# A change to a kernel

A Trainium2 kernel in Tile for eight cores. Each change is traced through the code before it is run; then its result is given, and at the end why.

## The inputs

From the reference program:

~~~python
D_MODEL = 1024
BATCH = 1
SEQ = 128
DEPTH = 1
DEC_BATCH = 1
DEC_SEQ = 512
PAST_LEN = 256
GRID_W = 64
POS_BASE = 10000.0
EPS = 1e-6
HG_HEADS = 4
HG_DK = 128
HG_DV = 128
HG_WIDTH = HG_HEADS * HG_DV
HG_CHUNK = 16
SG_GROUPS = 4
SG_WIDTH = 512
SG_GROUP_DIM = SG_WIDTH // SG_GROUPS
SG_CHUNK = 128
POOL_WINDOWS = (2, 4, 8, 16)
POOL_WIDTH = 512
POOL_GROUP_DIM = POOL_WIDTH // len(POOL_WINDOWS)
N_BRANCH = 3
IN_COLS = 5 * HG_WIDTH + 2 * SG_WIDTH + POOL_WIDTH + N_BRANCH * D_MODEL
D_FF = 2816
CONV_WIDTH = 3
N_MOD = 6
kernel_name = "hybrid_hgrn2_sgmlp_pool_diffusion_step"
_drawn_inputs = setup_float32
def setup_float32(seed: int = 0) -> dict:
    key = jax.random.key(0)
    ks = jax.random.split(key, 32)
    f32 = jnp.float32
    nrm = lambda k, shape, s: jax.random.normal(k, shape, f32) * s
    D = D_MODEL
    return {
        'x_prompt': nrm(ks[0], (BATCH, SEQ, D), 1.0),
        'x_sample': nrm(ks[1], (DEC_BATCH, DEC_SEQ, D), 1.0),
        'c': nrm(ks[2], (DEC_BATCH, D), 1.0),
        'state_hgrn': nrm(ks[3], (DEC_BATCH, DEPTH, 2, HG_HEADS, HG_DK, HG_DV), 0.5),
        'c_ctx': nrm(ks[4], (D,), 1.0),
        'norm_mix': 1.0 + nrm(ks[5], (DEPTH, D), 0.05),
        'norm_ffn': 1.0 + nrm(ks[6], (DEPTH, D), 0.05),
        'w_ada': nrm(ks[7], (DEPTH, D, N_MOD * D), 0.5 * D ** -0.5),
        'b_ada': nrm(ks[8], (DEPTH, N_MOD * D), 0.02),
        'w_in': nrm(ks[9], (DEPTH, D, IN_COLS), D ** -0.5),
        'lb_logits': nrm(ks[10], (DEPTH, 2, HG_WIDTH), 0.5),
        'hg_norm': 1.0 + nrm(ks[11], (DEPTH, HG_DV), 0.05),
        'w_branch_hg': nrm(ks[12], (DEPTH, HG_WIDTH, D), HG_WIDTH ** -0.5),
        'w_branch_sg': nrm(ks[13], (DEPTH, SG_WIDTH, D), SG_WIDTH ** -0.5),
        'w_branch_pool': nrm(ks[14], (DEPTH, POOL_WIDTH, D), POOL_WIDTH ** -0.5),
        'w_out': nrm(ks[15], (DEPTH, D, D), D ** -0.5),
        'sg_norm': 1.0 + nrm(ks[16], (DEPTH, SG_WIDTH), 0.05),
        'sg_w': nrm(ks[17], (DEPTH, SG_GROUPS, SG_CHUNK, SG_CHUNK), SG_CHUNK ** -0.5),
        'sg_b': 1.0 + nrm(ks[18], (DEPTH, SG_GROUPS, SG_CHUNK), 0.1),
        'pool_w': nrm(ks[19], (DEPTH, len(POOL_WINDOWS), POOL_GROUP_DIM, POOL_GROUP_DIM), POOL_GROUP_DIM ** -0.5),
        'pool_scale': 1.0 + nrm(ks[20], (DEPTH, POOL_WIDTH), 0.1),
        'ffn_up': nrm(ks[21], (DEPTH, D, 2 * D_FF), D ** -0.5),
        'ffn_conv_w': nrm(ks[22], (DEPTH, CONV_WIDTH, 2 * D_FF), CONV_WIDTH ** -0.5),
        'ffn_conv_b': nrm(ks[23], (DEPTH, 2 * D_FF), 0.02),
        'ffn_down': nrm(ks[24], (DEPTH, D_FF, D), D_FF ** -0.5),
        'final_norm': 1.0 + nrm(ks[25], (D,), 0.05),
    }
def setup_float32(seed=0):
    import zlib
    import numpy as np
    out = dict(_drawn_inputs(seed))
    spreads = {}
    factors = {'state_hgrn': 25.202,
     'norm_ffn': 4.078,
     'hg_norm': 8.0,
     'sg_norm': 8.0,
     'sg_b': 5.271,
     'pool_scale': 4.014,
     'ffn_conv_b': 8.0}
    for name, (base, spread) in spreads.items():
        noise = np.random.default_rng([zlib.crc32(name.encode()), seed]).standard_normal(out[name].shape)
        drawn = base * np.exp(spread * noise) if base else spread * noise
        out[name] = __import__('jax').numpy.asarray(drawn.astype(out[name].dtype))
    for name, factor in factors.items():
        out[name] = (out[name] * factor).astype(out[name].dtype)
    return out
def setup_inputs():
    return {k: jnp.asarray(v).astype(jnp.bfloat16) for k, v in setup_float32(0).items()}
~~~

## The kernel

This version passes the check below. Parts that the changes do not touch are left out, as marked.

~~~python
import numpy as np
import ml_dtypes
import concourse.bass as bass
from concourse import mybir
F32 = mybir.dt.float32
BF = mybir.dt.bfloat16
U16 = mybir.dt.uint16
I32 = mybir.dt.int32
AF = mybir.ActivationFunctionType
ALU = mybir.AluOpType
G8 = [list(range(8))]
D = 1024
EPS = 1e-6
NLEV = 7
def input_shard_spec():
    return {}
def _consts():
    bf = ml_dtypes.bfloat16
    t = np.arange(128)
    s_, t_ = np.meshgrid(t, t, indexing="ij")
    T = np.zeros((NLEV + 2, 128, 128), np.float32)
    M = np.zeros((6, 128, 32), np.uint16)
    for lv in range(NLEV):
        B = 128 >> lv
        m = (t_ // B) * B + B // 2 - 1
        right = (t_ % B) >= B // 2
        T[lv] = np.where(right, (s_ > m) & (s_ <= t_), (s_ > t_) & (s_ <= m))
    T[NLEV] = s_ <= t_
    T[NLEV + 1] = s_ > t_
    u, v = np.meshgrid(np.arange(32), np.arange(32), indexing="ij")
    for n, B in enumerate((32, 16, 8, 4, 2)):
        M[n] = np.tile((u // B == v // B) & (u % B < B // 2) & (v % B >= B // 2), (4, 1))
    M[5] = np.tile(u == v, (4, 1))
# ... lines 34 to 42 left out
    for c in range(8):
        d, w = c % 2, (2, 4, 8, 16)[c // 2]
        def full(n):
            a = np.zeros((n, n), np.float32)
            for q in range(n):
                lo, hi = max(q - w // 2, 0), min(q + w // 2, n)
                a[lo:hi, q] = 1.0 / (hi - lo)
                a[q, q] -= 1.0
            return a
# ... lines 52 to 62 left out
def kernel(tc, ins, outs):
# ... lines 64 to 68 left out
    sp = nc.sync.partition_id()
# ... lines 70 to 72 left out
    V, A, P, T = nc.vector, nc.scalar, nc.gpsimd, nc.tensor
    NT, NM = (NLEV + 2) * 128, 6 * 32
    SET6 = "natural_log_exp_and_others"
    def dep(a, b, sync=False):
        tc.add_manual_dep(a.ins, b.ins.name, mybir.DependencyInfo(
            mybir.DependencyClass.Sync if sync else mybir.DependencyClass.NoSync, mybir.DependencyReason.DATA),
            reason="order")
    last = {}
    def load(out, in_, after=None, eng=None):
        eng = eng or nc.sync
        i = eng.dma_start(out=out, in_=in_)
        if id(eng) in last:
            dep(i, last[id(eng)])
        last[id(eng)] = i
        if after is not None:
            dep(i, after, True)
        return i
    import contextlib
    st = contextlib.ExitStack()
    with st:
        cp = st.enter_context(tc.sbuf_pool(name="const", bufs=1))
        wp = st.enter_context(tc.sbuf_pool(name="wts", bufs=1))
        wk = st.enter_context(tc.sbuf_pool(name="work", bufs=1))
# ... lines 96 to 99 left out
        xo = p0.tile([80, D], BF, name="xo")
        pos_t = p0.tile([80, D], BF, name="pos_t")
        rowsA = cp.tile([16, 128], BF, name="rowsA")
        idt = cp.tile([128, 128], BF, name="idt")
# ... lines 104 to 112 left out
        wada_v = ins["w_ada"][0].rearrange("(k p) c -> p k c", p=128)
        wadaA = wb.tile([128, 8, 256], BF, name="wadaA")
        load(wadaA[:], wada_v[:, :, bass.ds(sp * 256, 256)])
        badaA = cp.tile([1, 256], BF, name="badaA")
        load(badaA[:], ins["b_ada"][:, bass.ds(sp * 256, 256)])
        rows = cp.tile([64, 128], BF, name="rows")
        RO = {}
# ... lines 120 to 126 left out
        NR = r0
        win = ins["w_in"][0].rearrange("(k p) c -> p k c", p=128)
        wf = wb.tile([128, 8, 128], BF, name="wf")
        wq = wb.tile([128, 8, 128], BF, name="wq")
        wi = wb.tile([128, 8, 320], BF, name="wi")
        wg = wb.tile([128, 8, 512], BF, name="wg")
# ... lines 133 to 135 left out
        CA = cp.tile([128, NT + NM + 128 + 768], U16, name="CA")
# ... lines 137 to 142 left out
        ones = cp.tile([128, 128], BF, name="ones")
        V.memset(ones[:], 1.0)
        eps = cp.tile([128, 1], F32, name="eps")
        V.memset(eps[:], EPS)
        def gather(src, dst, pat="R p f -> S p R f"):
            with tc.collective(replica_groups=G8, shared_outs=[dst], sems=1) as cc:
                inc = cc.remote_dma_broadcast_einops(dst, src, remote_sem=cc.sems[0], repeat=pat)
                cc.wait_inc(cc.sems[0], inc, acquire=[dst])
        def a2a(src, dst, pat="R p S f -> S p R f"):
            with tc.collective(replica_groups=G8, shared_outs=[dst], sems=1) as cc:
                inc = cc.remote_dma_broadcast_einops(dst, src, remote_sem=cc.sems[0], rearrange=pat)
                cc.wait_inc(cc.sems[0], inc, acquire=[dst])
        def bc(ap, n):
            return ap.unsqueeze(2).to_broadcast([ap.shape[0], ap.shape[1], n])
        vec = cp.tile([128, 64], F32, name="vec")
        hT_own = None
        xT = wk.tile([128, 8, 80], F32, name="xT")
        hT = wk.tile([128, 8, 640], BF, name="hT", tag="hT")
        cw = cp.tile([128, 6, 4], F32, name="cw")
        wsT = cp.tile([128, 128], BF, name="wsT")
        bcol = cp.tile([128, 1], F32, name="bcol")
        modA = wk.tile([128, 2, 8, 2], F32, name="modA")
        modB = wk.tile([128, 4, 8, 2], F32, name="modB")
        sc = wk.tile([128, 8, 2], BF, name="sc")
        A1 = wk.tile([128, 8, 2], F32, name="A1")
        xf = wk.tile([80, D], BF, name="xf")
        xgr = [p0.tile([128, 8, 328 - 8 * h], BF, name=f"xg{h}") for h in range(2)]
        xgs = [t[:, :, 0:320].rearrange("p r (k t) -> p r k t", k=4) for t in xgr]
        xhTs = [wk.tile([128, 328 - 8 * h], BF, name=f"xhT{h}") for h in range(2)]
        with tc.psum_pool(name="ps0", bufs=1) as ps0:
            pr = ps0.tile([128, 16], BF, name="pr")
            wt0 = ps0.tile([128, 512], F32, name="wt0")
            T.matmul(wt0[:, 0:64], lhsT=ones[:], rhs=ones[:, bass.ds(tpid % 2 * 64, 64)], start=True, stop=True)
            T.transpose(pr[:], rowsA[:], idt[:16, :16])
            vc = wk.tile([128, 16], F32, name="vc")
            ivc = V.tensor_copy(vc[:], pr[:])
            ec = wk.tile([128, 16], F32, name="ec")
# ... lines 180 to 188 left out
            sq = p0.tile([80, D], BF, name="sq")
            ss = wk.tile([80, 1], F32, name="ss")
# ... lines 191 to 194 left out
            xh = p0.tile([80, D], BF, name="xh")
            pm = ps0.tile([128, 2, 2], F32, name="pm")
# ... lines 197 to 203 left out
            for h in range(2):
                V.tensor_scalar(xh[:, h * 512:h * 512 + 512], xf[:, h * 512:h * 512 + 512], ss[:], None, op0=ALU.mult)
                px = ps0.tile([128, 4, 80], BF, name=f"px{h}")
# ... lines 207 to 210 left out
            pv = ps0.tile([128, 64], BF, name="pv")
# ... lines 212 to 233 left out
            s0 = cp.tile([128, 128], BF, name="s0")
# ... lines 235 to 240 left out
            wadaB = wb.tile([128, 8, 512], BF, name="wadaB")
            sgw = cp.tile([128, 128], BF, name="sgw")
            load(sgw[:], ins["sg_w"][0][bass.ds(hs, 1), :, :].rearrange("a t s -> t (a s)"))
            rows2 = cp.tile([1, 128], BF, name="rows2")
            load(rows2[:], ins["sg_b"][0][bass.ds(hs, 1), :])
            vgain = cp.tile([128, 64], BF, name="vgain")
            load(vgain[:], ins["sg_norm"][0][bass.ds(sp * 64, 64)].partition_broadcast(128))
            crows = cp.tile([4, 704], BF, name="crows")
# ... lines 249 to 255 left out
        o_snd = wk.tile([128, 8, 80], BF, name="o_snd")
        o_rcv = wk.tile([128, 8, 80], BF, name="o_rcv")
        sg_snd = wk.tile([64, 8, 80], BF, name="sg_snd")
        sg_rcv = wk.tile([64, 8, 80], BF, name="sg_rcv")
        pz_snd = wk.tile([128, 8, 128], BF, name="pz_snd")
        pz_rcv = wk.tile([128, 8, 128], BF, name="pz_rcv")
        P.memset(pz_snd[64:128, :, 48:128], 0.0)
        g_snd = wk.tile([128, 3, 8, 80], BF, name="g_snd")
        thg = wk.tile([128, 3, 8, 80], BF, name="thg")
        hgate = wk.tile([128, 4, 80], F32, name="hgate")
        merged = wk.tile([128, 8, 80], BF, name="merged")
        A2 = wk.tile([128, 8, 2], F32, name="A2")
        wsg = wb.tile([64, 8, D], BF, name="wsg")
        wpl = wb.tile([64, 8, 128], BF, name="wpl")
        wbp = wb.tile([128, 4, D], BF, name="wbp")
        wbh = wb.tile([128, 4, D], BF, name="wbh")
        wo = wb.tile([128, 8, D], BF, name="wo")
        wu = wp.tile([128, 8, 2, 352], BF, name="wu")
        wd = wp.tile([128, 3, D], BF, name="wd")
        with tc.psum_pool(name="psX", bufs=1) as psX, tc.psum_pool(name="psB", bufs=2) as psB:
            zf = psX.tile([128, 5, 128], F32, name="zf", tag="x")
            zqs = psB.tile([128, 512], F32, name="zqs", tag="w")
            zqp = psB.tile([128, 128], F32, name="zqp", tag="w")
# ... lines 279 to 290 left out
            eq = p2.tile([128, 640], F32, name="eq")
# ... lines 292 to 294 left out
            e = p2.tile([128, 5, 128], F32, name="e")
# ... lines 296 to 299 left out
            L = p2.tile([128, 5, 128], F32, name="L")
            A.activation(L[:], e[:], AF.Ln, bias=1.0)
            Lb = p2.tile([128, 5, 128], BF, name="Lb")
            iLb = V.tensor_copy(Lb[:], L[:])
            f = p2.tile([128, 5, 128], F32, name="f")
            A.activation(f[:], L[:], AF.Exp, scale=-1.0)
            ktok = p2.tile([128, 5, 128], BF, name="ktok")
            V.tensor_tensor(ktok[:], e[:], f[:], op=ALU.mult)
            A.activation(eq[:], eq[:], AF.Exp, scale=-1.0)
            PM = p2.tile([128, 2, 640], BF, name="PM")
            q1 = vp % 2
            def slot(e_, lo, hi):
                return PM[:, bass.ds(e_, 1), lo:hi].rearrange("p a t -> p (a t)")
            for src, lo, hi in ((zqs, 0, 512), (zqp, 512, 640)):
                V.scalar_tensor_tensor(slot(1 - q1, lo, hi), src[:], float(128 ** -0.5), eq[:, lo:hi], op0=ALU.mult, op1=ALU.mult)
            pk = psB.tile([128, 5, 128], BF, name="pk", tag="w")
# ... lines 316 to 318 left out
            Eall = p2.tile([128, NLEV + 1, 640], BF, name="Eall")
            Ev = []
            for l0, l1 in ((0, 4), (4, 8)):
                Dp = psB.tile([128, 4, 128], F32, name="Dp", tag="d")
# ... lines 323 to 328 left out
            Wc = p2.tile([128, 5, 32], BF, name="Wc")
            V.memset(Wc[:], 0.0)
            def blocks(dst, g0, g1):
                for j in range(5):
                    for b in range(4):
                        c0 = j * 128 + b * 32
                        T.matmul(dst[b * 32:b * 32 + 32, j, :], lhsT=g0[:, c0:c0 + 32], rhs=g1[:, c0:c0 + 32], start=True, stop=True)
            X = psX.tile([128, 5, 128], F32, name="X", tag="x")
            for lv in range(NLEV):
                B = 128 >> lv
                Dp = psB.tile([128, 4, 128], F32, name="Dp", tag="d")
                for j in range(4):
                    T.matmul(Dp[:, j, :], lhsT=Lb[:, j, :], rhs=Tt[:, lv, :], start=True, stop=True)
                E = Eall[:, lv, :]
# ... lines 343 to 353 left out
                else:
                    W = psB.tile([128, 5, 32], F32, name="W", tag="w")
                    blocks(W, Gt, Gt)
                    V.copy_predicated(Wc[:], Mt[:, lv - 2, :].unsqueeze(1).to_broadcast([128, 5, 32]), W[:])
                if lv == 1:
                    Dp = psB.tile([128, 4, 128], F32, name="Dp", tag="d")
                    for j in range(4):
                        T.matmul(Dp[:, j, :], lhsT=Tt[:, NLEV + 1, :], rhs=Lb[:, j, :], start=True, stop=True)
                    kend = p2.tile([128, 5, 128], BF, name="kend")
                    A.activation(Eall[:, NLEV, 0:512], Dp[:].rearrange("p j t -> p (j t)"), AF.Exp, scale=-1.0)
                    V.tensor_tensor(kend[:].rearrange("p j t -> p (j t)"), Eall[:, NLEV, :], ktok[:].rearrange("p j t -> p (j t)"), op=ALU.mult)
                    pdc = psB.tile([128, 5, 2], F32, name="pdc", tag="w")
                    for j in range(5):
                        T.matmul(pdc[:, j, :], lhsT=Lb[:, j, :], rhs=ones[:, 0:2], start=True, stop=True)
                    dec = p2.tile([128, 10], F32, name="dec")
                    A.activation(dec[:], pdc[:].rearrange("p j s -> p (j s)"), AF.Exp, scale=-1.0)
                if lv == 4:
                    Dp = psB.tile([128, 4, 128], F32, name="Dp", tag="d")
                    for j in range(4):
                        T.matmul(Dp[:, j, :], lhsT=Lb[:, j, :], rhs=Tt[:, NLEV, :], start=True, stop=True)
                    qpre = p2.tile([128, 4, 128], BF, name="qpre")
                    A.activation(qpre[:], Dp[:], AF.Exp, scale=-1.0)
                    V.tensor_tensor(qpre[:].rearrange("p j t -> p (j t)"), qpre[:].rearrange("p j t -> p (j t)"), slot(1 - q1, 0, 512), op=ALU.mult)
                if lv == 2:
                    W = psB.tile([128, 5, 32], F32, name="W", tag="w")
                    blocks(W, PM[:, 0, :], PM[:, 1, :])
                    V.copy_predicated(Wc[:], Mt[:, 5, :].unsqueeze(1).to_broadcast([128, 5, 32]), W[:])
                    Ssb = p2.tile([128, 5, 128], BF, name="Ssb")
# ... lines 382 to 393 left out
            itok = p2.tile([128, 5, 128], BF, name="itok")
            ztok = p2.tile([128, 5, 192], BF, name="ztok")
            for j0, j1 in ((0, 4), (4, 5)):
                zi = psB.tile([128, 4, 128], F32, name="zi", tag="f")
# ... lines 398 to 401 left out
            for j0, j1 in ((0, 2), (2, 4), (4, 5)):
                zi = psB.tile([128, 2, 192], F32, name="zu", tag="f")
# ... lines 404 to 407 left out
            U = psB.tile([128, 4, 128], F32, name="U", tag="d")
            for j in range(4):
                T.matmul(U[:, j, :], lhsT=kend[:, j, :], rhs=itok[:, j, :], start=True, stop=True)
            Up = psB.tile([128, 128], F32, name="Up", tag="w")
            iU = T.matmul(Up[:], lhsT=kend[:, 4, :], rhs=itok[:, 4, :], start=True, stop=True)
            Sall = p2.tile([128, 4, 128], F32, name="Sall")
            tp = [q1 * 3, q1 + 1, 2 - q1, q1 * (-3) + 3]
            def dsl(t, e_):
                return t[:, bass.ds(e_, 1), :].rearrange("p a v -> p (a v)")
            i_ = V.tensor_copy(dsl(Sall, tp[0]), s0[:])
# ... lines 418 to 421 left out
            Sb = p2.tile([128, 4, 128], BF, name="Sb")
            V.tensor_copy(Sb[:], Sall[:])
            oT = psX.tile([128, 5, 128], F32, name="oT", tag="x")
# ... lines 425 to 429 left out
            sfin = wk.tile([128, 128], BF, name="sfin")
            V.tensor_copy(sfin[:], Up[:])
            uv = p2.tile([128, 5, 128], BF, name="uv")
# ... lines 433 to 435 left out
            vsq = p2.tile([128, 5, 64], F32, name="vsq")
            V.tensor_tensor(vsq[:], uv[:, :, 64:128], uv[:, :, 64:128], op=ALU.mult)
            vss = p2.tile([128, 5], F32, name="vss")
            ivss = V.tensor_reduce(vss[:], vsq[:], axis=mybir.AxisListType.X, op=ALU.add)
            vssa = p2.tile([128, 8, 5], F32, name="vssa")
            gather(vss[:], vssa[:])
            a2a(o_snd[:], o_rcv[:])
            pws = psB.tile([128, 128], BF, name="pws", tag="w")
            T.transpose(pws[:], sgw[:], idt[:])
            V.tensor_copy(wsT[:], pws[:])
            pb = psB.tile([128, 2], F32, name="pb", tag="w")
            T.matmul(pb[:], lhsT=rows2[:], rhs=ones[0:1, 0:2], start=True, stop=True)
            V.tensor_copy(bcol[:], pb[:, 0:1])
            ppl = psX.tile([64, 5, 128], F32, name="ppl", tag="x")
# ... lines 450 to 458 left out
            px2 = psB.tile([128, 8, 80], BF, name="px2", tag="w")
# ... lines 460 to 465 left out
            zg_ = psB.tile([128, 384], F32, name="zg_", tag="f")
# ... lines 467 to 470 left out
            tg = p2.tile([128, 384], F32, name="tg")
# ... lines 472 to 477 left out
            osum = wk.tile([128, 4, 80], F32, name="osum")
            ov = o_rcv[:].rearrange("p (h e) t -> p h e t", e=2)
            iosum = V.tensor_tensor(osum[:], ov[:, :, 0, :], ov[:, :, 1, :], op=ALU.add)
            osq = p2.tile([128, 4, 80], BF, name="osq")
            iosq = V.tensor_tensor(osq[:], osum[:], osum[:], op=ALU.mult)
            def spatial():
                vr = p2.tile([128, 5], F32, name="vr")
                sp_o["vr"] = V.tensor_reduce(vr[:], vssa[:].rearrange("p r j -> p j r"), axis=mybir.AxisListType.X, op=ALU.add)
                va = p2.tile([128, 5], F32, name="va")
                vb = p2.tile([128, 5], F32, name="vb")
# ... lines 488 to 493 left out
                    sp_o["nw"] = V.scalar_tensor_tensor(va[:], vb[:], 1.5, va[:], op0=ALU.add, op1=ALU.mult)
                vr = va
                vn = p2.tile([128, 5, 64], BF, name="vn")
# ... lines 497 to 499 left out
                pmx = psB.tile([128, 320], F32, name="pmx", tag="w")
                sp_o["pmx"] = T.matmul(pmx[:], lhsT=wsT[:], rhs=vn[:].rearrange("p j c -> p (j c)"), start=True, stop=True)
                osg = p2.tile([128, 5, 64], BF, name="osg")
                V.scalar_tensor_tensor(osg[:], pmx[:].rearrange("p (j c) -> p j c", j=5), bcol[:], uv[:, :, 0:64], op0=ALU.add, op1=ALU.mult)
                psg = psB.tile([64, 5, 128], BF, name="psg", tag="w")
# ... lines 505 to 507 left out
                sp_o["sg"] = V.tensor_copy(sg_snd[:].rearrange("p r (j i) -> p j r i", j=5), psg[:].rearrange("p j (r i) -> p j r i", r=8))
            spatial()
            ors = wk.tile([128, 320], F32, name="ors")
            hgh = wk.tile([128, 1], F32, name="hgh")
# ... lines 512 to 514 left out
            og = wk.tile([128, 4, 80], F32, name="og")
            for a, b, c_ in ((0, 32, zr[:, :, 0, 0:32]), (32, 64, zr[:, :, 1, 0:32]), (64, 80, zr[:, :, 0, 32:48])):
                V.scalar_tensor_tensor(og[:, :, a:b], c_, hg_, osum[:, :, a:b], op0=ALU.mult, op1=ALU.mult)
            pp1 = psB.tile([128, 4, 80], F32, name="pp1", tag="w")
# ... lines 519 to 522 left out
            pss = psB.tile([128, 320], F32, name="pss", tag="w")
            ipss = T.matmul(pss[:], lhsT=ones[:], rhs=osq[:].rearrange("p h t -> p (h t)"), start=True, stop=True)
            dep(ipss, ipp)
            pool_o = wk.tile([128, 4, 80], BF, name="pool_o")
            ipool = V.tensor_tensor(pool_o[:], pp1[:], bc(vec[:, RO["psc"]:RO["psc"] + 4], 80), op=ALU.mult)
            gsig, g3 = [], {}
            for n_, m in enumerate((2, 0, 1)):
                zs = psB.tile([128, 512], F32, name="zs", tag="d")
                zp = psB.tile([128, 128], F32, name="zp", tag="f")
# ... lines 532 to 543 left out
                a2a(g_snd[:, m], thg[:, m])
            dep(sp_o["pmx"], g3[4])
            dep(sp_o["psg0"], g3[7])
            dep(sp_o["pp0"], sp_o["psg"])
            pre6 = A.preload_act_table_set(SET6)
            for i_ in gsig:
                dep(pre6, i_)
            i_ = A.activation(ors[:], pss[:], AF.Ln, scale=1.0 / 128, bias=eps[:])
            dep(i_, pre6)
            iors = A.activation(ors[:], ors[:], AF.Exp, scale=-0.5)
            on = wk.tile([128, 4, 80], BF, name="on")
            ion = V.tensor_tensor(on[:].rearrange("p h t -> p (h t)"), og[:].rearrange("p h t -> p (h t)"), ors[:], op=ALU.mult)
            badaB = cp.tile([1, 512], BF, name="badaB")
            load(badaB[:], ins["b_ada"][:, bass.ds(sp * 512 + 2048, 512)])
            for q in range(2):
                load(wadaB[:, q * 4:q * 4 + 4, :], wada_v[:, q * 4:q * 4 + 4, bass.ds(sp * 512 + 2048, 512)], after=(iuv, ippl)[q])
            for q in range(4):
                load(wo[:, :, q * 256:q * 256 + 256], wov[:, :, q * 256:q * 256 + 256], after=gsig[3 + 2 * q]) if q < 2 else None
# ... lines 562 to 564 left out
        GW = ((0, 33), (32, 80))
        x1c = [wk.tile([128, 8, hi - lo], F32, name=f"x1{n}") for n, (lo, hi) in enumerate(GW)]
        h2c = [wk.tile([128, 8, hi - lo], BF, name=f"h2o{n}") for n, (lo, hi) in enumerate(GW)]
        h2g = [wk.tile([128, 8, 8, hi - lo], BF, name=f"h2g{n}") for n, (lo, hi) in enumerate(GW)]
        with tc.psum_pool(name="psC", bufs=2, reuse_waits="tile") as psC:
            macc = p3.tile([128, 2, 320], BF, name="macc")
            pe_b = [None]
            def branch(gi, kt, lhs, rhs):
                pb_ = psC.tile([128, 2, 512], F32, name="pb_", tag="big", bufs=3)
                for b in range(2):
                    for m in range(4):
                        for k in range(kt):
                            M_ = b * 4 + m
                            pe_b[0] = T.matmul(pb_[:, b, m * 80:(m + 1) * 80], lhsT=lhs(k, M_), rhs=rhs(k), start=k == 0, stop=k == kt - 1)
                th = thg[:, gi].rearrange("p (b m) t -> p b (m t)", b=2)
                return pb_[:, :, 0:320], th
            pmB = psC.tile([128, 4, 2], F32, name="pmB", tag="s")
            for m in range(4):
                for k in range(8):
                    T.matmul(pmB[:, m, :], lhsT=wadaB[:, k, m * 128:m * 128 + 128], rhs=sc[:, k, :], start=k == 0, stop=False)
                ipm = T.matmul(pmB[:, m, :], lhsT=badaB[:, m * 128:m * 128 + 128], rhs=ones[0:1, 0:2], start=False, stop=True)
            modB_own = wk.tile([128, 8], F32, name="modB_own")
            imb = V.tensor_copy(modB_own[:], pmB[:].rearrange("p m s -> p (m s)"))
            gather(modB_own[:], modB[:].rearrange("p t (r f) s -> p (t r) (f s)", r=2))
            mt = p3.tile([128, 2, 320], BF, name="mt")
            pbp, th = branch(2, 4, lambda k, m: wbp[:, k, m * 128:(m + 1) * 128], lambda k: pool_o[:, k, :])
            paces = [V.scalar_tensor_tensor(macc[:], th, 1.0, pbp, op0=ALU.add, op1=ALU.mult)]
            pbh, th = branch(0, 4, lambda k, m: wbh[:, k, m * 128:(m + 1) * 128], lambda k: on[:, k, :])
            paces.append(V.scalar_tensor_tensor(mt[:], th, 1.0, pbh, op0=ALU.add, op1=ALU.mult))
            for q in (2, 3):
                load(wo[:, :, q * 256:q * 256 + 256], wov[:, :, q * 256:q * 256 + 256], after=paces[q - 2])
            V.tensor_tensor(macc[:], macc[:], mt[:], op=ALU.add)
            pbs, th = branch(1, 8, lambda k, m: wsg[:, k, m * 128:(m + 1) * 128], lambda k: sg_rcv[:, k, :])
            mg = merged[:].rearrange("p (b m) t -> p b (m t)", b=2)
            for b in range(2):
# ... lines 600 to 604 left out
            for q in range(2):
                for a in range(2):
                    load(wu[:, q * 4:q * 4 + 4, a, :], wuv[:, q * 4:q * 4 + 4, a, bass.ds(sp * 352, 352)], after=imrg)
            V.tensor_scalar(modB[:, 0], modB[:, 0], 0.5, None, op0=ALU.mult)
            V.scalar_tensor_tensor(A2[:], modB[:, 2], 1.0, bc(vec[:, RO["nffn"]:RO["nffn"] + 8], 2), op0=ALU.add, op1=ALU.mult)
            pc = psC.tile([128, 6, 4], BF, name="pc", tag="s")
            for a in range(2):
                for m in range(3):
                    w = 128 if m < 2 else 96
                    i_ = T.transpose(pc[:w, a * 3 + m, :], crows[:, a * 352 + m * 128:a * 352 + m * 128 + w], idt[:4, :4])
                    dep(i_, pe_b[0])
            for a in range(2):
                A.activation(cw[:, a * 3:a * 3 + 2, :], pc[:, a * 3:a * 3 + 2, :], AF.Copy)
                A.activation(cw[:96, a * 3 + 2, :], pc[:96, a * 3 + 2, :], AF.Copy)
            wt1 = psC.tile([128, 2, 512], F32, name="wt1", tag="big", bufs=3)
            for _ in range(3):
                i_ = T.matmul(wt1[:, 0, :], lhsT=idt[:], rhs=wbp[:, 0, 0:512], start=True, stop=True)
                dep(i_, pe_b[0])
                wlast = i_
            xadd, laststat = [], None
            po = [psC.tile([128, 4, 80], F32, name=f"po{b}", tag="s") for b in range(2)]
            for kh in range(2):
                for M_ in range(8):
                    for k in range(kh * 4, kh * 4 + 4):
                        i_ = T.matmul(po[M_ // 4][:, M_ % 4, :], lhsT=wo[:, k, M_ * 128:(M_ + 1) * 128],
                                      rhs=merged[:, k, :], start=k == 0 and M_ % 4 == 0, stop=k == 7 and M_ % 4 == 3)
                        dep(i_, wlast)
                        wlast = i_
            for n, (lo, hi) in enumerate(GW):
                x1, h2o, w = x1c[n], h2c[n], hi - lo
                parts = [(lo, min(hi, 64), 1)] + ([(64, hi, 0)] if hi > 64 else [])
                sq_ = p3.tile([128, 8, w], BF, name=f"sqa{n}")
                xn = p3.tile([128, 8, w], F32, name=f"xn{n}")
# ... lines 638 to 650 left out
                p_ = psC.tile([128, w], F32, name=f"pa{n}", tag="big", bufs=3)
# ... lines 652 to 661 left out
                r_ = p3.tile([128, w], F32, name=f"ra{n}")
# ... lines 663 to 669 left out
        sall = wk.tile([128, 8, 128], BF, name="sall")
# ... lines 671 to 674 left out
        UW, UL = (257, 259, 129), (256, 258, 128)
        CW = (32, 32, 16)
        h2n = [lt.tile([128, 8, UW[n]], BF, name=f"h2n{n}") for n in range(3)]
        P.memset(h2n[1][:, :, 130:131], 0.0)
        first, nats = {}, {}
        def natural(n):
            ga = h2g[0][:].rearrange("p r k t -> p k r t")
            gb = h2g[1][:].rearrange("p r k t -> p k r t")
# ... lines 683 to 697 left out
        xhi = [lt.tile([128, 8, w], BF, name=f"xhi{n}") for n, w in enumerate(CW)]
        xlo = [lt.tile([128, 8, w], BF, name=f"xlo{n}") for n, w in enumerate(CW)]
# ... lines 700 to 708 left out
        acts = [[lt.tile([128, UL[n]], BF, name=f"act{n}{m}") for m in range(3)] for n in range(3)]
        y_snd = [lt.tile([128, 8, 8, w], BF, name=f"ysnd{n}") for n, w in enumerate(CW)]
        y_rcv = [lt.tile([128, 8, 8, w], BF, name=f"yrcv{n}") for n, w in enumerate(CW)]
        fos = [lt.tile([w, D], BF, name=f"fo{n}") for n, w in enumerate(CW)]
        falls = [lt.tile([w, 8, D], BF, name=f"fall{n}") for n, w in enumerate(CW)]
        with tc.psum_pool(name="psD", bufs=2, reuse_waits="tile") as psD:
            pe_prev = [None]
            def pe(i):
                dep(i, pe_prev[0])
                pe_prev[0] = i
                return i
            cvs, us, cvi = {}, {}, {}
            def up(n, ma=((0, 0), (0, 1), (1, 0), (1, 1), (2, 0), (2, 1)), conv_=True):
                for m, a in ma:
                    w = 128 if m < 2 else 96
                    U = psD.tile([128, UW[n]], F32, name="U", tag=f"u{a}")
                    for k in range(8):
                        lw = wu[:, k, a, m * 128:m * 128 + w]
                        if n == 0 and m == 0 and a == 0:
                            ga = h2g[0][:, :, k, :]
                            pe(T.matmul(U[:w, 0:256].rearrange("p (j r i) -> p j r i", j=2, r=8), lhsT=lw,
                                          rhs=ga[:, :, 0:32].rearrange("p r (j i) -> p j r i", j=2),
                                          start=k == 0, stop=False))
                            pe(T.matmul(U[:w, 256:257], lhsT=lw, rhs=ga[:, 0, 32:33], start=False, stop=k == 7))
                        else:
                            pe(T.matmul(U[:w, :], lhsT=lw, rhs=h2n[n][:, k, :], start=k == 0, stop=k == 7))
                    us[n, m, a] = U
                if conv_:
                    conv(n, ma)
            def conv(n, ma):
                L_ = UL[n]
                for m, a in ma:
                    w = 128 if m < 2 else 96
                    U = us[n, m, a]
                    ci = a * 3 + m
                    cv = lt.tile([128, L_], F32, name=f"cv{a}{n}", bufs=2)
                    cb = lt.tile([128, L_], BF if a else F32, name=f"cb{a}{n}", bufs=2)
                    w0, w1, w2 = (cw[:w, ci, x:x + 1] for x in range(3))
                    c_ = 0 if n == 0 else 1
                    cvi[n, m, a] = A.activation(cv[:w, :], U[:w, c_:c_ + L_], AF.Identity, bias=cw[:w, ci, 3:4], scale=w1)
                    convs.append(cvi[n, m, a])
                    if n == 0:
                        i_ = V.scalar_tensor_tensor(cv[:w, 1:L_], U[:w, 0:L_ - 1], w0, cv[:w, 1:L_], op0=ALU.mult, op1=ALU.add)
                        V.scalar_tensor_tensor(cb[:w, :], U[:w, 1:L_ + 1], w2, cv[:w, :], op0=ALU.mult, op1=ALU.add)
                    else:
                        i_ = V.scalar_tensor_tensor(cv[:w, 0:L_ - 1], U[:w, 2:L_ + 1], w2, cv[:w, 0:L_ - 1], op0=ALU.mult, op1=ALU.add)
                        V.scalar_tensor_tensor(cb[:w, :], U[:w, 0:L_], w0, cv[:w, :], op0=ALU.mult, op1=ALU.add)
                    first[n, m, a] = i_
                    cvs[a] = cb
                    if a == 0:
                        continue
                    sl = lt.tile([128, L_], BF, name=f"sl{n}", bufs=2)
                    silus.append(A.activation(sl[:w, :], cvs[0][:w, :], AF.Silu))
                    dep(silus[-1], pre18)
                    V.tensor_tensor(acts[n][m][:w, :], sl[:w, :], cvs[1][:w, :], op=ALU.mult)
            def down(n):
                for M_ in range(8):
                    y = psD.tile([128, 256], F32, name="y", tag="y", bufs=4)
                    for k in range(3):
                        w = 128 if k < 2 else 96
                        lw = wd[:w, k, M_ * 128:(M_ + 1) * 128]
                        if n == 1:
                            a_ = acts[1][k][:w, :]
                            rhs = bass.AP(a_.tensor, a_.offset, [list(a_.ap[0]), [130, 2], [1, 128]])
                            pe(T.matmul(y[:].rearrange("p (b t) -> p b t", b=2), lhsT=lw, rhs=rhs, start=k == 0, stop=k == 2))
                        else:
                            pe(T.matmul(y[:], lhsT=lw, rhs=acts[n][k][:w, :], start=k == 0, stop=k == 2))
                    for jn, (j0, j1, s) in enumerate(((0, 2, 1),) if n == 0 else ((0, 1, 1), (1, 2, 0))):
                        g = modB[:, 3, M_, s:s + 1]
                        o_ = y_snd[n][:, :, M_, j0 * 16:j1 * 16].rearrange("p r (j i) -> p j r i", i=16)
                        i_ = y[:, j0 * 128:j1 * 128].rearrange("p (j r i) -> p j r i", r=8, i=16)
                        if (M_ + jn) % 2:
                            evac[n, 1, M_] = A.activation(o_, i_, AF.Copy, scale=g)
                        else:
                            evac[n, 0, M_] = i_ = V.tensor_scalar(o_, i_, g, None, op0=ALU.mult)
                            if n == 1 and M_ == 2:
                                first["d1"] = i_
                a2a(y_snd[n][:].rearrange("p r m t -> p r (m t)"), y_rcv[n][:].rearrange("p r m t -> p r (m t)"))
            def down_last(k0, k1):
                for k in range(k0, k1):
                    w = 128 if k < 2 else 96
                    for M_ in range(8):
                        pe(T.matmul(yl[M_ // 4][:, M_ % 4, :], lhsT=wd[:w, k, M_ * 128:(M_ + 1) * 128], rhs=acts[2][k][:w, :],
                                    start=k == 0 and M_ % 4 == 0, stop=k == 2 and M_ % 4 == 3))
                if k1 == 3:
                    for M_ in range(4, 8):
                        ievl = A.activation(y_snd[2][:, :, M_, :], yl[1][:, M_ - 4, :].rearrange("p (r i) -> p r i", r=8), AF.Copy, scale=modB[:, 3, M_, 1:2])
                    evac[2] = V.tensor_tensor(y_snd[2][:, :, 0:4, :].rearrange("p r m i -> p m r i"),
                                              yl[0][:].rearrange("p m (r i) -> p m r i", r=8),
                                              modB[:, 3, 0:4, 1:2].unsqueeze(3).to_broadcast([128, 4, 8, 16]), op=ALU.mult)
                    dep(first["sq1"], ievl)
                    a2a(y_snd[2][:].rearrange("p r m t -> p r (m t)"), y_rcv[2][:].rearrange("p r m t -> p r (m t)"))
            def total(n):
                y2 = psD.tile([128, 8, CW[n]], F32, name=f"y2{n}", tag="y", bufs=4)
                y2f = y2[:].rearrange("p m t -> p (m t)")
                pe(T.matmul(y2f, lhsT=idt[:], rhs=xhi[n][:].rearrange("p m t -> p (m t)"), start=True, stop=False))
                pe(T.matmul(y2f, lhsT=idt[:], rhs=xlo[n][:].rearrange("p m t -> p (m t)"), start=False, stop=False))
                for r in range(8):
                    pe(T.matmul(y2f, lhsT=idt[:], rhs=y_rcv[n][:, r].rearrange("p m t -> p (m t)"), start=False, stop=r == 7))
                return y2
            o1 = outs[1][0].rearrange("(j r i) d -> j i r d", j=4, r=8)
            fx = {}
            def start(n):
                w = CW[n]
                x2 = total(n)
                xb2 = lt.tile([128, 8, w], BF, name=f"xb2{n}")
                i_ = V.tensor_tensor(xb2[:], x2[:], bc(vec[:, RO["fin"]:RO["fin"] + 8], w), op=ALU.mult)
                if n == 0:
                    first["x20"] = i_
                sq_ = lt.tile([128, 8, w], BF, name=f"sqf{n}")
                first[f"sq{n}"] = A.activation(sq_[:], x2[:], AF.Square)
                fx[n] = (sq_, xb2)
            def final(n):
                w = CW[n]
                sq_, xb2 = fx[n]
                p_ = psD.tile([w, 1], F32, name=f"pq{n}", tag="y", bufs=4)
                for k in range(8):
                    pe(T.matmul(p_[:], lhsT=sq_[:, k, :], rhs=ones[:, 0:1], start=k == 0, stop=k == 7))
                if n < 2:
                    pf = psD.tile([w, D], BF, name=f"pf{n}", tag=("y", "u0")[n], bufs=(4, 2)[n])
                    pfs = (pf[:, 0:512], pf[:, 512:1024])
                else:
                    pfs = [psD.tile([w, 512], BF, name=f"pf2{h}", tag=f"u{h}")[:] for h in range(2)]
                for k in range(8):
                    pe(T.transpose(pfs[k // 4][:, (k % 4) * 128:(k % 4) * 128 + 128], xb2[:, k, :], idt[:]))
                r3 = lt.tile([w, 1], F32, name=f"r3{n}")
                if n == 0:
                    va = lt.tile([w, 1], F32, name="va3")
                    vb = lt.tile([w, 1], F32, name="vb3")
                    V.tensor_scalar(r3[:], p_[:], 1.0 / D, EPS, op0=ALU.mult, op1=ALU.add)
                    V.tensor_scalar(va[:].bitcast(I32), r3[:].bitcast(I32), 1, None, op0=ALU.arith_shift_right)
                    P.tensor_scalar(va[:].bitcast(I32), va[:].bitcast(I32), -1, 0x5F3759DF, op0=ALU.mult, op1=ALU.add)
                    for _ in range(2):
                        P.tensor_tensor(vb[:], va[:], va[:], op=ALU.mult)
                        P.tensor_tensor(vb[:], vb[:], r3[:], op=ALU.mult)
                        P.tensor_scalar(vb[:], vb[:], -0.5, 1.5, op0=ALU.mult, op1=ALU.add)
                        P.tensor_tensor(va[:], va[:], vb[:], op=ALU.mult)
                    r3 = va
                else:
                    i_ = A.activation(r3[:], p_[:], AF.Ln, scale=1.0 / D, bias=eps[:w])
                    dep(i_, pre6)
                    A.activation(r3[:], r3[:], AF.Exp, scale=-0.5)
                if n == 0:
                    ifo = A.activation(fos[n][:], pf[:], AF.Copy, scale=r3[:])
                elif n == 1:
                    V.tensor_scalar(fos[n][:], pf[:], r3[:], None, op0=ALU.mult)
                else:
                    A.activation(fos[n][:, 0:512], pfs[0], AF.Copy, scale=r3[:])
                    V.tensor_scalar(fos[n][:, 512:1024], pfs[1], r3[:], None, op0=ALU.mult)
                gather(fos[n][:], falls[n][:])
                if n == 0:
                    for j in range(2):
                        nc.sync.dma_start(out=o1[j], in_=falls[0][j * 16:j * 16 + 16, :, :])
                elif n == 1:
                    nc.sync.dma_start(out=o1[2], in_=falls[1][0:16, :, :])
                    nc.scalar.dma_start(out=outs[0][0].rearrange("(r i) d -> i r d", r=8), in_=falls[1][16:32, :, :])
                else:
                    nc.sync.dma_start(out=o1[3], in_=falls[2][:, :, :])
                return ifo if n == 0 else None
            silus, convs, evac = [], [], {}
            pre18 = A.preload_act_table_set("silu_and_others")
            dep(pre18, lastexp)
            wtile = psD.tile([128, 512], F32, name="wtile", tag="y", bufs=4)
            for _ in range(2):
                warm = T.matmul(wtile[:], lhsT=idt[:], rhs=wu[:, 0].rearrange("p a c -> p (a c)")[:, 0:512], start=True, stop=True)
                dep(warm, laststat)
                pe_prev[0] = warm
# ... lines 876 to 879 left out
            load(wd[:, 0:2, :], ins["ffn_down"][0][bass.ds(sp * 352, 256), :].rearrange("(k p) d -> p k d", p=128), after=convs[0])
            load(wd[0:96, 2, :], ins["ffn_down"][0][bass.ds(sp * 352 + 256, 96), :])
            for e_ in range(2):
                load(outs[2][0, 0, e_].rearrange("h k v -> k h v"), sall[:].rearrange("k (h e) v -> k e h v", e=2)[:, e_])
            up(1, ((0, 0), (0, 1), (1, 0)), False)
            conv(1, ((0, 0),))
            down(0)
            conv(1, ((0, 1), (1, 0)))
            dep(cvi[1, 0, 1], evac[0, 1, 5])
            dep(first[1, 0, 1], evac[0, 0, 6])
            up(1, ((1, 1), (2, 0), (2, 1)))
            start(0)
            up(2, ((0, 0), (0, 1)), False)
            down(1)
            ifo0 = final(0)
            conv(2, ((0, 0), (0, 1)))
            dep(cvi[2, 0, 0], evac[1, 1, 4])
            dep(first[2, 0, 0], evac[1, 0, 4])
            up(2, ((1, 0), (1, 1), (2, 0), (2, 1)))
            dep(ifo0, convs[-1])
# ... lines 900 to 903 left out
            yl = [psD.tile([128, 4, 128], F32, name=f"yl{b}", tag=f"u{b}") for b in range(2)]
            down_last(0, 3)
            wt2 = psD.tile([128, 256], F32, name="wt2", tag="y", bufs=4)
            final(1)
            for _ in range(6):
                pe(T.matmul(wt2[:], lhsT=idt[:], rhs=wu[:, 0].rearrange("p a c -> p (a c)")[:, 0:256], start=True, stop=True))
            start(2)
            final(2)
            for q in ((0, 0, 1), (0, 1, 0), (0, 1, 1), (0, 2, 0)):
                dep(first[q], nats[1])
            dep(first["d1"], first["x20"])
~~~

## The check

Each version is built for the chip and then run in the instruction-level simulator with its race detector on. The run must end, and the outputs must be finite and agree with the reference within bounds. A version can fail by a data race, a semaphore race, a deadlock, NaN or inf, wrong values, a read of memory that it has not written, or a refusal by the build. The simulator fills memory that was never written with NaN and refuses most reads of bytes that still belong to an earlier tile. Tile gives a tile its slot at its first write; tiles of one tag take their slots in the order in which the code first writes them, while other ready work may be reordered; a deadlock over slots is found when the kernel is built. The race detector takes semaphore waits and drains, with what follows from them, as order. Queue order serves between TensorE's matmuls and transposes, except in the row-tile case below; on another engine it does not order a compute instruction's write after an earlier compute instruction's read, whatever the distance. It also counts as data races, when nothing orders them, two engines on one PSUM bank and 32-partition quadrant, reads included; two matmuls from different row tiles of one tiling mode into one bank and quadrant; and two Pool instructions in which different Q7 cores both read or both write the same 16 partitions, the cores being counted from each operand's start partition. A wait on an engine's compute instruction covers its earlier compute instructions. Most reads of SBUF or PSUM bytes last written under another tensor's name are refused, padding included.

## Change 1, to the kernel above

~~~diff
--- before.py
+++ after.py
@@ -555,10 +555,12 @@
             ion = V.tensor_tensor(on[:].rearrange("p h t -> p (h t)"), og[:].rearrange("p h t -> p (h t)"), ors[:], op=ALU.mult)
             badaB = cp.tile([1, 512], BF, name="badaB")
             load(badaB[:], ins["b_ada"][:, bass.ds(sp * 512 + 2048, 512)])
-            for q in range(2):
-                load(wadaB[:, q * 4:q * 4 + 4, :], wada_v[:, q * 4:q * 4 + 4, bass.ds(sp * 512 + 2048, 512)], after=(iuv, ippl)[q])
             for q in range(4):
-                load(wo[:, :, q * 256:q * 256 + 256], wov[:, :, q * 256:q * 256 + 256], after=gsig[3 + 2 * q]) if q < 2 else None
+                load(wadaB[:, q * 2:q * 2 + 2, :], wada_v[:, q * 2:q * 2 + 2, bass.ds(sp * 512 + 2048, 512)], after=(iuv, iuv, ippl, sp_o["nw"])[q])
+            for q in range(4):
+                load(wo[:, 0:4, q * 256:q * 256 + 256], wov[:, 0:4, q * 256:q * 256 + 256], after=(gsig[3], gsig[5], sp_o["sg"], iors)[q])
+            for q in range(4):
+                load(wo[:, 4:8, q * 256:q * 256 + 256], wov[:, 4:8, q * 256:q * 256 + 256], after=ion)
         s2.close()
         s3 = contextlib.ExitStack()
         p3 = s3.enter_context(tc.sbuf_pool(name="p3", bufs=1, reuse_waits="tile"))
@@ -578,21 +580,11 @@
                             pe_b[0] = T.matmul(pb_[:, b, m * 80:(m + 1) * 80], lhsT=lhs(k, M_), rhs=rhs(k), start=k == 0, stop=k == kt - 1)
                 th = thg[:, gi].rearrange("p (b m) t -> p b (m t)", b=2)
                 return pb_[:, :, 0:320], th
-            pmB = psC.tile([128, 4, 2], F32, name="pmB", tag="s")
-            for m in range(4):
-                for k in range(8):
-                    T.matmul(pmB[:, m, :], lhsT=wadaB[:, k, m * 128:m * 128 + 128], rhs=sc[:, k, :], start=k == 0, stop=False)
-                ipm = T.matmul(pmB[:, m, :], lhsT=badaB[:, m * 128:m * 128 + 128], rhs=ones[0:1, 0:2], start=False, stop=True)
-            modB_own = wk.tile([128, 8], F32, name="modB_own")
-            imb = V.tensor_copy(modB_own[:], pmB[:].rearrange("p m s -> p (m s)"))
-            gather(modB_own[:], modB[:].rearrange("p t (r f) s -> p (t r) (f s)", r=2))
             mt = p3.tile([128, 2, 320], BF, name="mt")
             pbp, th = branch(2, 4, lambda k, m: wbp[:, k, m * 128:(m + 1) * 128], lambda k: pool_o[:, k, :])
             paces = [V.scalar_tensor_tensor(macc[:], th, 1.0, pbp, op0=ALU.add, op1=ALU.mult)]
             pbh, th = branch(0, 4, lambda k, m: wbh[:, k, m * 128:(m + 1) * 128], lambda k: on[:, k, :])
             paces.append(V.scalar_tensor_tensor(mt[:], th, 1.0, pbh, op0=ALU.add, op1=ALU.mult))
-            for q in (2, 3):
-                load(wo[:, :, q * 256:q * 256 + 256], wov[:, :, q * 256:q * 256 + 256], after=paces[q - 2])
             V.tensor_tensor(macc[:], macc[:], mt[:], op=ALU.add)
             pbs, th = branch(1, 8, lambda k, m: wsg[:, k, m * 128:(m + 1) * 128], lambda k: sg_rcv[:, k, :])
             mg = merged[:].rearrange("p (b m) t -> p b (m t)", b=2)
@@ -605,6 +597,15 @@
             for q in range(2):
                 for a in range(2):
                     load(wu[:, q * 4:q * 4 + 4, a, :], wuv[:, q * 4:q * 4 + 4, a, bass.ds(sp * 352, 352)], after=imrg)
+            pmB = psC.tile([128, 4, 2], F32, name="pmB", tag="s")
+            for m in range(4):
+                for k in range(8):
+                    i_ = T.matmul(pmB[:, m, :], lhsT=wadaB[:, k, m * 128:m * 128 + 128], rhs=sc[:, k, :], start=k == 0, stop=False)
+                    dep(i_, pe_b[0])
+                ipm = T.matmul(pmB[:, m, :], lhsT=badaB[:, m * 128:m * 128 + 128], rhs=ones[0:1, 0:2], start=False, stop=True)
+            modB_own = wk.tile([128, 8], F32, name="modB_own")
+            imb = V.tensor_copy(modB_own[:], pmB[:].rearrange("p m s -> p (m s)"))
+            gather(modB_own[:], modB[:].rearrange("p t (r f) s -> p (t r) (f s)", r=2))
             V.tensor_scalar(modB[:, 0], modB[:, 0], 0.5, None, op0=ALU.mult)
             V.scalar_tensor_tensor(A2[:], modB[:, 2], 1.0, bc(vec[:, RO["nffn"]:RO["nffn"] + 8], 2), op0=ALU.add, op1=ALU.mult)
             pc = psC.tile([128, 6, 4], BF, name="pc", tag="s")
@@ -617,9 +618,9 @@
                 A.activation(cw[:, a * 3:a * 3 + 2, :], pc[:, a * 3:a * 3 + 2, :], AF.Copy)
                 A.activation(cw[:96, a * 3 + 2, :], pc[:96, a * 3 + 2, :], AF.Copy)
             wt1 = psC.tile([128, 2, 512], F32, name="wt1", tag="big", bufs=3)
-            for _ in range(3):
+            for _ in range(1):
                 i_ = T.matmul(wt1[:, 0, :], lhsT=idt[:], rhs=wbp[:, 0, 0:512], start=True, stop=True)
-                dep(i_, pe_b[0])
+                dep(i_, ipm)
                 wlast = i_
             xadd, laststat = [], None
             po = [psC.tile([128, 4, 80], F32, name=f"po{b}", tag="s") for b in range(2)]
@@ -761,7 +762,7 @@
                     silus.append(A.activation(sl[:w, :], cvs[0][:w, :], AF.Silu))
                     dep(silus[-1], pre18)
                     V.tensor_tensor(acts[n][m][:w, :], sl[:w, :], cvs[1][:w, :], op=ALU.mult)
-            def down(n):
+            def down(n, mid=None):
                 for M_ in range(8):
                     y = psD.tile([128, 256], F32, name="y", tag="y", bufs=4)
                     for k in range(3):
@@ -781,22 +782,25 @@
                             evac[n, 1, M_] = A.activation(o_, i_, AF.Copy, scale=g)
                         else:
                             evac[n, 0, M_] = i_ = V.tensor_scalar(o_, i_, g, None, op0=ALU.mult)
-                            if n == 1 and M_ == 2:
-                                first["d1"] = i_
+                    if mid is not None and M_ == 2:
+                        mid()
                 a2a(y_snd[n][:].rearrange("p r m t -> p r (m t)"), y_rcv[n][:].rearrange("p r m t -> p r (m t)"))
             def down_last(k0, k1):
                 for k in range(k0, k1):
                     w = 128 if k < 2 else 96
                     for M_ in range(8):
-                        pe(T.matmul(yl[M_ // 4][:, M_ % 4, :], lhsT=wd[:w, k, M_ * 128:(M_ + 1) * 128], rhs=acts[2][k][:w, :],
-                                    start=k == 0 and M_ % 4 == 0, stop=k == 2 and M_ % 4 == 3))
+                        pe(T.matmul(yl[YB[M_]][:, M_ - YO[YB[M_]], :], lhsT=wd[:w, k, M_ * 128:(M_ + 1) * 128], rhs=acts[2][k][:w, :],
+                                    start=k == 0 and M_ in YO, stop=k == 2 and M_ in (3, 4, 7)))
                 if k1 == 3:
-                    for M_ in range(4, 8):
-                        ievl = A.activation(y_snd[2][:, :, M_, :], yl[1][:, M_ - 4, :].rearrange("p (r i) -> p r i", r=8), AF.Copy, scale=modB[:, 3, M_, 1:2])
+                    for M_ in range(5, 8):
+                        ievl = A.activation(y_snd[2][:, :, M_, :], yl[2][:, M_ - 5, :].rearrange("p (r i) -> p r i", r=8), AF.Copy, scale=modB[:, 3, M_, 1:2])
                     evac[2] = V.tensor_tensor(y_snd[2][:, :, 0:4, :].rearrange("p r m i -> p m r i"),
                                               yl[0][:].rearrange("p m (r i) -> p m r i", r=8),
                                               modB[:, 3, 0:4, 1:2].unsqueeze(3).to_broadcast([128, 4, 8, 16]), op=ALU.mult)
+                    V.tensor_scalar(y_snd[2][:, :, 4, :], yl[1][:, 0, :].rearrange("p (r i) -> p r i", r=8), modB[:, 3, 4, 1:2], None, op0=ALU.mult)
+                    evac["l"] = ievl
                     dep(first["sq1"], ievl)
+                    dep(first["xb1"], evac[2])
                     a2a(y_snd[2][:].rearrange("p r m t -> p r (m t)"), y_rcv[2][:].rearrange("p r m t -> p r (m t)"))
             def total(n):
                 y2 = psD.tile([128, 8, CW[n]], F32, name=f"y2{n}", tag="y", bufs=4)
@@ -813,8 +817,7 @@
                 x2 = total(n)
                 xb2 = lt.tile([128, 8, w], BF, name=f"xb2{n}")
                 i_ = V.tensor_tensor(xb2[:], x2[:], bc(vec[:, RO["fin"]:RO["fin"] + 8], w), op=ALU.mult)
-                if n == 0:
-                    first["x20"] = i_
+                first["x20" if n == 0 else f"xb{n}"] = i_
                 sq_ = lt.tile([128, 8, w], BF, name=f"sqf{n}")
                 first[f"sq{n}"] = A.activation(sq_[:], x2[:], AF.Square)
                 fx[n] = (sq_, xb2)
@@ -849,22 +852,22 @@
                     dep(i_, pre6)
                     A.activation(r3[:], r3[:], AF.Exp, scale=-0.5)
                 if n == 0:
-                    ifo = A.activation(fos[n][:], pf[:], AF.Copy, scale=r3[:])
+                    for h in range(2):
+                        A.activation(fos[n][:, h * 512:h * 512 + 512], pfs[h], AF.Copy, scale=r3[:])
                 elif n == 1:
                     V.tensor_scalar(fos[n][:], pf[:], r3[:], None, op0=ALU.mult)
                 else:
                     A.activation(fos[n][:, 0:512], pfs[0], AF.Copy, scale=r3[:])
                     V.tensor_scalar(fos[n][:, 512:1024], pfs[1], r3[:], None, op0=ALU.mult)
+            def send(n):
                 gather(fos[n][:], falls[n][:])
                 if n == 0:
-                    for j in range(2):
-                        nc.sync.dma_start(out=o1[j], in_=falls[0][j * 16:j * 16 + 16, :, :])
+                    pass
                 elif n == 1:
                     nc.sync.dma_start(out=o1[2], in_=falls[1][0:16, :, :])
                     nc.scalar.dma_start(out=outs[0][0].rearrange("(r i) d -> i r d", r=8), in_=falls[1][16:32, :, :])
                 else:
                     nc.sync.dma_start(out=o1[3], in_=falls[2][:, :, :])
-                return ifo if n == 0 else None
             silus, convs, evac = [], [], {}
             pre18 = A.preload_act_table_set("silu_and_others")
             dep(pre18, lastexp)
@@ -890,25 +893,30 @@
             up(1, ((1, 1), (2, 0), (2, 1)))
             start(0)
             up(2, ((0, 0), (0, 1)), False)
-            down(1)
-            ifo0 = final(0)
+            down(1, lambda: final(0))
+            send(0)
             conv(2, ((0, 0), (0, 1)))
             dep(cvi[2, 0, 0], evac[1, 1, 4])
             dep(first[2, 0, 0], evac[1, 0, 4])
             up(2, ((1, 0), (1, 1), (2, 0), (2, 1)))
-            dep(ifo0, convs[-1])
             start(1)
             pre6 = A.preload_act_table_set(SET6)
             for i_ in silus:
                 dep(pre6, i_)
-            yl = [psD.tile([128, 4, 128], F32, name=f"yl{b}", tag=f"u{b}") for b in range(2)]
+            yl = [psD.tile([128, 4, 128], F32, name=f"yl{b}", tag=f"u{b % 2}") for b in range(3)]
+            YO, YB = (0, 4, 5), (0, 0, 0, 0, 1, 2, 2, 2)
             down_last(0, 3)
+            for j in range(2):
+                i_ = nc.sync.dma_start(out=o1[j], in_=falls[0][j * 16:j * 16 + 16, :, :])
+                dep(i_, evac["l"], True)
             wt2 = psD.tile([128, 256], F32, name="wt2", tag="y", bufs=4)
             final(1)
-            for _ in range(6):
+            send(1)
+            for _ in range(2):
                 pe(T.matmul(wt2[:], lhsT=idt[:], rhs=wu[:, 0].rearrange("p a c -> p (a c)")[:, 0:256], start=True, stop=True))
             start(2)
             final(2)
+            send(2)
             for q in ((0, 0, 1), (0, 1, 0), (0, 1, 1), (0, 2, 0)):
                 dep(first[q], nats[1])
-            dep(first["d1"], first["x20"])
+            dep(evac[1, 0, 2], first["x20"])
~~~

### Trace

1. Hunks in order.
 - wadaB comes in four quarter loads. wo comes in eight loads, four for k 0:4 and four for k 4:8, with new `after` instructions.
 - The pmB block, its copy and its gather move from before the branches to after the wu loads; the wo loads paced by `paces` go.
 - wt1 falls from three matmuls to one, ordered after `ipm`.
 - `down` gains `mid`; `first["d1"]` goes.
 - yl becomes three banks, with `YO` and `YB` as index tables; `evac["l"]` and a dep on `first["xb1"]` are new.
 - `final(0)` writes fos[0] in two halves. `send` is split off, and the o1[0:2] stores move behind `evac["l"]`.
 - At the end, the call order changes, six wt2 matmuls become two, and one dep is renamed.

2. Do the loads cover the bytes? wadaB: q*2 to q*2+2 for q 0..3 gives k 0..7, columns 0:512. wo: k 0:4 at columns 0, 256, 512, 768, then k 4:8 at the same columns, so all of [128, 8, 1024]. The names `iuv`, `ippl`, `gsig[3]`, `gsig[5]` served before. `sp_o["nw"]` and `sp_o["sg"]` are set in `spatial()`, which is called earlier, and `iors` and `ion` are assigned just above. Covered.

3. Can the sync-queue chain stall on itself? `load` orders each load behind the last one, and the tail now waits for `ion`. `ion` needs og and ors, thus osum, the gate projections and pss. None of these needs a load that follows in the chain: the later ones are wu, wd and sall. The chain runs wadaB, wo, wu (after `imrg`), and each waits only on earlier compute. The removed `paces` waits guarded nothing in wo's bytes, since wo's readers, the po matmuls, come later and get Tile's semaphores.

4. Moved pmB: tag "s" has two slots. Order of first writes is still pmB, pc, po0, po1. po0 takes pmB's slot once `imb` has read it, and po1 takes pc's slot once the cw copies have read it. "big" is 3 × 2 banks plus 2 for "s", 8 banks in all. wt1 is fourth in "big" and takes pbp's slot, read by the first `paces` entry. No cycle: `ipm` needs wadaB, badaB, sc and ones only.

5. Is pmB's accumulation still right? Each m starts with `start=k == 0` in one bank, and the Trainium skill says on its PSUM page that such a start clears the bits of the whole bank. A problem would need m=1, k=0 to be queued before m=0's last matmul. The new `dep(i_, pe_b[0])` holds every k matmul until the last branch matmul. wadaB stands before wo in the load chain, and wo's second half waits on `ion`, which the second branch consumes. badaB is loaded before wadaB. By then the operands should be present, but the code order inside `pmB` holds with or without the gate; the earlier version had no such gate and passed. This looks safer than before, not worse.

6. Readers of modB: the first printed one is `V.tensor_scalar(modB[:, 0], ...)`, after the moved gather. Lines 600 to 604 are left out and sit between the old and new place; whether they name `imb` or modB cannot be read. The 0.5 scaling of modB[:, 0] printed after them suggests the gate is applied later.

7. wt1: one matmul with `dep(i_, ipm)`, then `wlast`. The po chain starts from it: kh=0 uses wo k 0:4 and kh=1 uses k 4:8, start only at k=0 and M_%4==0. Unchanged arithmetic.

8. `mid` in `down(1)`: after M_=2 it runs `final(0)`. Tag "y", four slots, in write order: y20, y0, y1, y2, pq0, pf0, y3, y4, y5, y6, y7. Each takes a slot that is free: y20's is free after xb2 and sqf of n=0, those of y0, y1 and y2 after their evacuations, pq0's after the VectorE r3 op, pf0's after the two ScalarE copies. Those copies wait on the Pool chain on va, which waits on nothing from y3 onward. Does PE block for ever at pq0? It needs sqf0, which needs total(0), queued before down(1). It does not.

9. `evac[1, 0, 2]`: M_=2, jn=0 gives an even sum, so the VectorE branch assigns it; it is the old `first["d1"]`. `evac[1, 1, 4]` (jn=1) and `evac[1, 0, 4]` (jn=0) exist too.

10. The halves of pf0: pf is [32, 1024] bf16, 2048 bytes, one bank; `pfs[h]` are its 512-column views. The transposes of k 0..7 fill both, and two copies on one engine read them. fos[0] is whole before `send(0)`'s gather. The collectives keep their order: a2a of y_snd[1], then the gather of fos[0], as before, alike on every core.

11. yl: YB maps M_ 0-3 to 0, 4 to 1, 5-7 to 2; the offsets are M_, 0, and M_-5. Starts fall at M_ 0, 4, 5 with k=0, one per bank; stops at 3, 4, 7 with k=2. Within yl0, M_=1 at k=0 has no start, finds cleared bits and overwrites; later k add. Reads: yl0 all four, yl1 only column 0, yl2 columns 0..2, all written. VectorE reads yl0 and yl1, ScalarE reads yl2, in different banks, so no collision.

12. Slots for yl: "u0" goes U(2,1,0), U(2,2,0), yl0, yl2, pf1, pf20. yl2 waits for conv(2,2,0), whose U matmuls are earlier on PE. pf1 takes yl0's slot after `evac[2]`, and pf20 takes yl2's after `ievl`. "u1": yl1, then pf21. `dep(first["xb1"], evac[2])` puts xb2 of n=1 behind `evac[2]`; pf1 needs both, and the yl matmuls need neither xb1 nor sq1. y21 stays held until then, but its slot is not needed before pq2, four tiles on. No cycle is formed.

13. y_snd[2] columns 0:4 and 4 come from VectorE, 5:8 from ScalarE; all eight are written before the a2a. `YO` and `YB` are bound before `down_last(0, 3)` runs. The tensor_scalar takes one PSUM input and a [128, 1] scalar: legal.

14. o1[0:2] stores: falls[0] has been acquired by `send(0)`, and the sync dep on `evac["l"]` only delays them. Later sync DMAs wait at most on `ievl`, which the final a2a needs anyway. The removed `dep(ifo0, convs[-1])` was order on ScalarE only; the Copy function is in every table set, so its place around pre6 is harmless.

15. The forecast is a pass. The riskiest new access is the early pf0 among the y tiles, closed by the ScalarE copies that read `pfs[h]` without needing any later y. What remains is the unseen use of `imb` or modB in lines 600 to 604, and the group order inside pmB.

Verdict before the run: it passes the check (chance of passing: 82 in 100).

### Result

The version passed the check.

## Why change 1 passed

A near version read memory that it had not written, or went out of bounds:

~~~text
concourse.bass_interp.WorkerFailure: Worker process crashed during simulation: 1 (exit code 1), 2 (exit code 1), 3 (exit code 1), 4 (exit code 1), 5 (exit code 1), 6 (exit code 1), 7 (exit code 1), 8 (exit code 1)
Worker 1 raised RuntimeError: Attempt to read data for sbuf tensor modB_158 (id: 27) accessed memory that's uninitialized
(The other workers' errors are in this exception's `raised`, and on stderr.)
~~~

From that version to this one:

~~~diff
--- before.py
+++ after.py
@@ -598,6 +598,4 @@
                 for a in range(2):
                     load(wu[:, q * 4:q * 4 + 4, a, :], wuv[:, q * 4:q * 4 + 4, a, bass.ds(sp * 352, 352)], after=imrg)
-            V.tensor_scalar(modB[:, 0], modB[:, 0], 0.5, None, op0=ALU.mult)
-            V.scalar_tensor_tensor(A2[:], modB[:, 2], 1.0, bc(vec[:, RO["nffn"]:RO["nffn"] + 8], 2), op0=ALU.add, op1=ALU.mult)
             pmB = psC.tile([128, 4, 2], F32, name="pmB", tag="s")
             for m in range(4):
@@ -609,4 +607,6 @@
             imb = V.tensor_copy(modB_own[:], pmB[:].rearrange("p m s -> p (m s)"))
             gather(modB_own[:], modB[:].rearrange("p t (r f) s -> p (t r) (f s)", r=2))
+            V.tensor_scalar(modB[:, 0], modB[:, 0], 0.5, None, op0=ALU.mult)
+            V.scalar_tensor_tensor(A2[:], modB[:, 2], 1.0, bc(vec[:, RO["nffn"]:RO["nffn"] + 8], 2), op0=ALU.add, op1=ALU.mult)
             pc = psC.tile([128, 6, 4], BF, name="pc", tag="s")
             for a in range(2):
~~~

The easiest place to break was the moved gather. Change 1 takes the `pmB` matmuls, `imb` and `gather(modB_own[:], modB[:]...)` from before the branches to after the `wu` loads. Apart from the in-place scaling of `modB[:, 0]`, the gather is the only printed writer of `modB`.

The gather's `cc.wait_inc(cc.sems[0], inc, acquire=[dst])` executes nothing by default. It makes this core's later accesses of `dst` wait for the count, not those traced before it, a settled rule of the tools. A read traced before the call therefore gets no wait and finds bytes that nothing has written.

In the passing version `V.tensor_scalar(modB[:, 0], modB[:, 0], 0.5, ...)` and the `A2` line, which reads `modB[:, 2]`, follow the gather, so both wait for it. The near version differs only in having those two lines before the `pmB` block. Its message is "Attempt to read data for sbuf tensor modB_158 (id: 27) accessed memory that's uninitialized". The message does not name the instruction; likely it is the `tensor_scalar`, the first of the two. Before the change, both lines were safe because the gather stood ahead of the branches.

On a chip such a read would take whatever SBUF held, spoiling `A2` (not run).

The trace in hindsight. The forecast was right. Step 6 decided it: it finds the first printed reader of `modB` "after the moved gather". Step 15 nevertheless names pf0 as the riskiest access, while the near run points to `modB`.

Step 4 is false in "`ipm` needs wadaB, badaB, sc and ones only": the k matmuls of its group also wait through `dep(i_, pe_b[0])`, as step 5 itself says. No cycle follows, since no branch matmul needs `pmB`.

Step 6 guessed about left-out lines 600 to 604; the pass shows that nothing there reads `modB` unwritten. Step 5 rested on the code order inside `pmB`, which holds with or without the gate; the pass shows no wrong sum from that order in the simulator.

To carry over. When a gather is moved later in a Tile kernel, list every reader of its destination and check that each stands after the call, because `acquire=` holds only later accesses.
